# A change to a kernel

A Trainium2 kernel in raw Bass. Each change is traced through the code before it is run; then its result is given, and at the end why.

## The inputs

From the reference program:

~~~python
D_MODEL = 2048
BATCH = 1
SEQ = 256
DEPTH = 1
DEC_BATCH = 8
DEC_SEQ = 8
PAST_LEN = 256
PAGE_SIZE = 128
GLA_HEADS = 4
GLA_DK = 128
GLA_DV = 256
GLA_GATE_RANK = 16
GLA_TAU = 16.0
GLA_CHUNK = 64
GLA_WIDTH = GLA_HEADS * GLA_DV
NSA_HEADS = 16
NSA_KV = 4
NSA_GROUP = NSA_HEADS // NSA_KV
NSA_HD = 64
NSA_WIDTH = NSA_HEADS * NSA_HD
CMP_LEN = 32
CMP_STRIDE = 16
CMP_HIDDEN = 2 * NSA_HD
SEL_LEN = 64
SEL_TOPN = 16
WINDOW = 512
Q_BLOCK = 128
ROPE_THETA = 10000.0
MIX_WIDTH = GLA_WIDTH + NSA_WIDTH
D_FF = 5632
LN_EPS = 1e-5
ALPHA = (2.0 * DEPTH) ** 0.25
BETA = (8.0 * DEPTH) ** -0.25
NEG = -1e30
SPLIT_SIZES = (GLA_HEADS * GLA_DK, GLA_HEADS * GLA_DK, GLA_WIDTH, GLA_GATE_RANK, GLA_WIDTH,
               NSA_WIDTH, NSA_KV * NSA_HD, NSA_KV * NSA_HD, NSA_KV * NSA_HD, NSA_KV * NSA_HD,
               NSA_KV * NSA_HD, NSA_KV * NSA_HD, NSA_HEADS * 3)
IN_WIDTH = sum(SPLIT_SIZES)
SPLIT_POINTS = tuple(int(p) for p in np.cumsum(SPLIT_SIZES)[:-1])
~~~

The reference program's inputs, by name, type and shape:

~~~text
x_prompt: float32 [1, 256, 2048]
x_sample: float32 [8, 8, 2048]
cache_cmp_kv: float32 [1, 20, 128, 2, 4, 64]
cache_slc_kv: float32 [1, 20, 128, 2, 4, 64]
cache_win_kv: float32 [1, 8, 256, 2, 4, 64]
state_gla: float32 [1, 8, 4, 128, 256]
page_table: int32 [8, 2]
w_ffn1_in: float32 [1, 2048, 11264]
w_ffn1_out: float32 [1, 5632, 2048]
w_in: float32 [1, 2048, 5696]
w_gla_gate2: float32 [1, 16, 512]
b_gla_gate2: float32 [1, 512]
gla_norm_g: float32 [1, 256]
cmp_pos: float32 [1, 2, 32, 64]
cmp_w1: float32 [1, 2, 2048, 128]
cmp_w2: float32 [1, 2, 128, 64]
w_out: float32 [1, 2048, 2048]
w_ffn2_in: float32 [1, 2048, 11264]
w_ffn2_out: float32 [1, 5632, 2048]
ln_g: float32 [1, 3, 2048]
ln_b: float32 [1, 3, 2048]
~~~

## The kernel

This version passes the check below. Parts that the changes do not touch are left out, as marked.

~~~python
from contextlib import ExitStack
import numpy as np
import concourse.bass as bass
from concourse import mybir
from concourse.alu_op_type import AluOpType as ALU
ACT = mybir.ActivationFunctionType
F32 = mybir.dt.float32
F32R = mybir.dt.float32r
U8 = mybir.dt.uint8
I32 = mybir.dt.int32
AX = mybir.AxisListType
P = 128
D = 2048
KD = D // P
TP, NB, TS = 256, 8, 8
T = TP + NB * TS
PAST, PAGE = 256, 128
NPG = PAST // PAGE
D_FF = 5632
FT = D_FF // P
FC = 11
CH = FT // FC
GH, DV = 4, 256
NH, KV, G, HD = 16, 4, 4, 64
CL, CS = 32, 16
NC = (TP - CL) // CS + 1
# ... lines 27 to 37 left out
T_GQ, T_GK, T_GV, T_GR, T_NQ, T_KV, NT = 0, 4, 8, 16, 24, 32, 44
T_OG = 0
K_ID, K_MEAN, K_RMS, K_ROT, K_COS, K_SIN = 0, 128, 256, 384, 512, 832
K_RESET, K_CAUSAL, K_CMP, K_NEW, K_SEQ = 1152, 1472, 1984, 2016, 2064
K_ALL = 2072
def constants():
# ... lines 44 to 53 left out
    pos = np.concatenate([np.arange(TP), np.tile(PAST + np.arange(TS), NB)]).astype(np.float32)
# ... lines 55 to 69 left out
    own = np.where((n >= 8) & (n - 8 <= i % TS), 0.0, NEG)
    c[:, K_NEW:K_NEW + 16] = own
    c[:, K_NEW + 16:K_NEW + 32] = own
    c[:, K_NEW + 32:K_NEW + 48] = np.where(n < NC, 0.0, NEG)
    for b in range(NB):
        c[b * TS:(b + 1) * TS, K_SEQ + b] = 1.0
# ... lines 76 to 90 left out
class Layer:
    pass
def build(nc, A, O):
    ctx = ExitStack()
    with ctx:
        L = Layer()
        L.nc, L.A, L.O, L.ctx = nc, A, O, ctx
        L.scope = ctx
        def sem(name):
            return ctx.enter_context(nc.semaphore(name))
        def sb(name, shape, dt=F32, scope=None):
            return (scope or ctx).enter_context(nc.sbuf_tensor(name, shape, dt))
        L.sem, L.sb = sem, sb
        L.bank = [ctx.enter_context(nc.psum_tensor(f"bank{i}", [P, 512], F32)) for i in range(8)]
        L.cst = sb("cst", [P, K_ALL])
        L.lvl = sb("lvl", [P, LEVELS, T], U8)
        L.ln_g = sb("ln_g", [P, 3, KD])
        L.ln_b = sb("ln_b", [P, 3, KD])
        L.xT = sb("xT", [P, KD, T])
# ... lines 110 to 115 stand in the diff
        L.split = [sem(f"split{a}") for a in range(2)]
        L.multiplied = [sem(f"multiplied{a}") for a in range(2)]
        L.taken = [sem(f"taken{a}") for a in range(2)]
        L.added = [sem(f"added{a}") for a in range(2)]
        L.hidden_made = sem("hidden_made")
        L.cst_loaded = sem("cst_loaded")
        L.stored = sem("stored")
        L.n_stored = 0
        L.q = 0
        L.q_own = 0
        L.y = 0
# ... lines 127 to 133 stand in the diff
        with ExitStack() as mixing:
            L.kv_tok = sb("kv_tok", [P, 3, 12 * P], scope=mixing)
            L.gate_tok = sb("gate_tok", [P, 3, 48], scope=mixing)
            with ExitStack() as s:
                L.v_gla = sb("v_gla", [P, 3, GH * DV], scope=s)
                turn_projection(L)
                gla(L, s)
            with ExitStack() as s:
                L.k_cmp = sb("k_cmp", [P, NB + 1, 2, 16], scope=s)
                L.v_small = sb("v_small", [16, 3, NB + 1, 256], scope=s)
# ... lines 144 to 151 left out
        ffn(L, "ffn2", "w_ffn2_in", "w_ffn2_out")
# ... lines 153 to 155 left out
def open_operands(L, when):
    L.operands = ExitStack()
    L.xh = L.sb("xh_" + when, [P, KD, T], F32R, L.operands)
    L.xl = L.sb("xl_" + when, [P, KD, T], F32R, L.operands)
    L.wh = [L.sb(f"wh{a}_{when}", [P, KD * P], F32R, L.operands) for a in range(2)]
    L.wl = [L.sb(f"wl{a}_{when}", [P, KD * P], F32R, L.operands) for a in range(2)]
def load_inputs(L):
    nc, A, bank = L.nc, L.A, L.bank
    scope = ExitStack()
    with scope:
        x_tok = L.proj[:].rearrange("p k t -> p (k t)")[:, 0:3 * D].rearrange("p (t d) -> p t d", t=3)
        x_loaded, turned, hi_made, bank_free = (
            L.sem("x_loaded"), L.sem("x_turned"), L.sem("x_hi_made"), L.sem("x_bank_free"))
        levels = L.proj[:, 24:32].bitcast(I32)
        levels_loaded = L.sem("levels_loaded")
        ident = L.cst[:, K_ID:K_ID + P]
        with nc.Block() as block:
            @block.sync
            def _(sp):
                sp.dma_start(L.cst[:], A["consts"]).then_inc(L.cst_loaded, 16)
# ... lines 176 to 179 left out
                sp.dma_start(levels, A["levels"]).then_inc(levels_loaded, 16)
# ... lines 181 to 192 left out
            def _(pe):
                pe.wait_ge(L.cst_loaded, 7 * 16)
                pe.wait_ge(x_loaded, 32)
                for k in range(KD):
                    if k >= 4:
                        pe.wait_ge(bank_free, k - 3)
                    for t in range(3):
                        n = P if t < 2 else T - TP
                        last = pe.transpose(bank[k % 4][:, t * P:t * P + n],
                                            x_tok[0:n, t, k * P:(k + 1) * P], ident[0:n, 0:n])
                    last.then_inc(turned, 1)
            @block.scalar
            def _(act):
                for k in range(KD):
                    act.wait_ge(turned, k + 1)
                    act.activation(L.xT[:, k], bank[k % 4][:, 0:T], ACT.Copy, scale=ALPHA)
                    act.activation(L.xh[:, k], bank[k % 4][:, 0:T], ACT.Copy).then_inc(hi_made, 1)
            @block.vector
            def _(dve):
                for a in range(2):
                    for s in (L.split[a], L.multiplied[a], L.taken[a], L.added[a]):
                        dve.sem_inc(s, 1)
                dve.sem_inc(L.hidden_made, 1)
                for k in range(KD):
                    dve.wait_ge(hi_made, k + 1)
                    dve.tensor_tensor(L.xl[:, k], bank[k % 4][:, 0:T], L.xh[:, k].bitcast(F32),
                                      ALU.subtract).then_inc(bank_free, 1)
def multiply_unit(L, pe, q, a, nk, moving, first_wait=None):
    out = L.bank[a][:, 0:T]
    pe.wait_ge(L.split[a], q + 2)
    pe.wait_ge(L.taken[a], q + 1)
    hi, lo = moving
    for k in range(nk):
        if first_wait is not None:
            first_wait(k)
        w = slice(k * P, (k + 1) * P)
        pe.matmul(out, L.wh[a][:, w], hi[:, k], start=(k == 0), stop=False)
        pe.matmul(out, L.wh[a][:, w], lo[:, k], start=False, stop=False)
        last = pe.matmul(out, L.wl[a][:, w], hi[:, k], start=False, stop=(k == nk - 1))
    last.then_inc(L.multiplied[a], 1)
def split_pair(L, dve, q, landed, per, own_q, nk):
    n = nk * P
    for a in range(2):
        dve.wait_ge(landed[a], own_q * per + per)
        dve.wait_ge(L.multiplied[a], q + 1)
        dve.tensor_copy(L.wh[a][:, 0:n], L.raw[a][:, 0:n]).then_inc(L.hi[a], 1)
        dve.wait_ge(L.hi[a], q + 1)
        dve.tensor_tensor(L.wl[a][:, 0:n], L.raw[a][:, 0:n], L.wh[a][:, 0:n].bitcast(F32),
                          ALU.subtract).then_inc(L.split[a], 1)
def load_unit(L, sp, q, a, src, nk):
# ... lines 243 to 254 stand in the diff
        hl = L.sb(name + "_hl", [P, FC, T], F32R, scope)
        gate, up, hid = (L.proj[:, i] for i in range(3))
        part = [L.proj[:, 3 + a] for a in range(2)]
        product, hi_done = L.sem(name + "_product"), L.sem(name + "_hidden_hi")
# ... lines 259 to 287 stand in the diff
                        if k == FC - 1:
# ... lines 289 to 323 stand in the diff
    L.h += FT
def take_parts(L, act, part, q, y, scale):
    for a in range(2):
        act.wait_ge(L.multiplied[a], q + 2)
        act.wait_ge(L.added[a], y + 1)
        act.activation(part[a], L.bank[a][:, 0:T], ACT.Copy, scale=scale).then_inc(L.taken[a], 1)
def add_parts(L, pool, part, q, n):
    for a in range(2):
        pool.wait_ge(L.taken[a], q + 2)
        x = L.xT[:, bass.ds(n * 2 + a, 1), :]
        pool.tensor_tensor(x, x, part[a].rearrange("p (o t) -> p o t", o=1), ALU.add
                           ).then_inc(L.added[a], 1)
def rsqrt_steps(L, act, dve, var, work, done, n0, part):
    v, r, t = work[:, 0], work[:, 1], work[:, 2]
    if part == 0:
        dve.tensor_scalar(v, var, EPS, None, ALU.add).then_inc(done, 1)
    if part == 1:
        act.wait_ge(done, n0 + 1)
        act.activation(t, v, ACT.Sqrt).then_inc(done, 1)
    if part == 2:
        steps = [
            lambda: dve.reciprocal(r, t),
            lambda: dve.tensor_tensor(t, v, r, ALU.mult),
            lambda: dve.tensor_tensor(t, t, r, ALU.mult),
            lambda: dve.tensor_scalar(t, t, -0.5, 1.5, ALU.mult, ALU.add),
            lambda: dve.tensor_tensor(r, r, t, ALU.mult),
        ]
        for i, s in enumerate(steps):
            dve.wait_ge(done, n0 + 2 + i)
            s().then_inc(done, 1)
        dve.wait_ge(done, n0 + 7)
# ... lines 355 to 363 stand in the diff
        sq, z, work = L.proj[:, 0:4], L.proj[:, 4:8], L.proj[:, 8:11]
        with nc.Block() as block:
            @block.tensor
            def _(pe):
                for k in range(KD):
                    mm = pe.matmul(bank[2][:, 0:T], ones, xT[:, k], start=(k == 0), stop=(k == KD - 1))
                mm.then_inc(mean_ready, 1)
                for k in range(KD):
                    pe.wait_ge(squared, k + 1)
                    pe.matmul(bank[3][:, 0:T], ones, sq[:, k % 4], start=(k == 0),
                              stop=(k == KD - 1)).then_inc(summed, 1)
            @block.scalar
            def _(act):
                for k in range(KD):
                    act.wait_ge(centred, k + 1)
                    if k >= 4:
                        act.wait_ge(summed, k - 3)
                    act.activation(sq[:, k % 4], xT[:, k], ACT.Square).then_inc(squared, 1)
                rsqrt_steps(L, act, None, None, work, root, 0, 1)
                for k in range(KD):
                    act.wait_ge(scaled, k + 1)
                    if not last and k >= 4:
                        act.wait_ge(lo_made, k - 3)
                        act.wait_ge(kept, k - 3)
                    out = xT[:, k] if last else z[:, k % 4]
                    act.activation(out, xT[:, k], ACT.Identity, scale=L.ln_g[:, n, k:k + 1],
                                   bias=L.ln_b[:, n, k:k + 1]).then_inc(shifted, 1)
                    if not last:
                        act.wait_ge(shifted, k + 1)
                        act.activation(L.xh[:, k], z[:, k % 4], ACT.Copy).then_inc(hi_made, 1)
            @block.vector
            def _(dve):
                dve.wait_ge(mean_ready, 1)
                for k in range(KD):
                    dve.tensor_tensor(xT[:, k], xT[:, k], bank[2][:, 0:T], ALU.subtract
                                      ).then_inc(centred, 1)
                dve.wait_ge(summed, KD)
                rsqrt_steps(L, None, dve, bank[3][:, 0:T], work, root, 0, 0)
                rsqrt_steps(L, None, dve, None, work, root, 0, 2)
                def lo(k):
                    dve.wait_ge(hi_made, k + 1)
                    dve.tensor_tensor(L.xl[:, k], z[:, k % 4], L.xh[:, k].bitcast(F32), ALU.subtract
                                      ).then_inc(lo_made, 1)
                for k in range(KD):
                    dve.tensor_tensor(xT[:, k], xT[:, k], work[:, 1], ALU.mult).then_inc(scaled, 1)
# ... lines 409 to 414 left out
            def _(pool):
                if not last:
                    for k in range(KD):
                        pool.wait_ge(shifted, k + 1)
                        pool.tensor_scalar(xT[:, k], z[:, k % 4], ALPHA, None, ALU.mult
                                           ).then_inc(kept, 1)
def projection(L):
# ... lines 422 to 428 left out
    q0, own0 = L.q, L.q_own
# ... lines 430 to 433 left out
    scope = ExitStack()
    with scope:
        w_small = L.sb("w_small", [P, KD, 80], scope=scope)
        cleared = L.sem("w_small_cleared")
        with nc.Block() as block:
            @block.sync
            def _(sp):
                sp.wait_ge(cleared, 1)
# ... lines 442 to 449 left out
                with sp.Fori(0, 2) as h:
                    with sp.Fori(0, 2) as gg:
                        for a in range(2):
                            sp.wait_ge(L.split[a], h * 2 + gg + (q0 + 12 + 1))
# ... lines 454 to 468 left out
            def _(pe):
# ... lines 470 to 473 left out
                for k in range(KD):
                    mm = pe.matmul(L.bank[2][0:80, 0:T], w_small[:, k], L.xT[:, k],
# ... lines 476 to 491 left out
def turn_projection(L):
    nc, A, O, bank, proj = L.nc, L.A, L.O, L.bank, L.proj
    roped = [T_NQ + i for i in range(8)] + [T_KV + i for i in (0, 1, 4, 5, 8, 9)]
    NR = len(roped)
    ident = L.cst[:, K_ID:K_ID + P]
    rotated, by_cos, by_sin, rope_done = (L.sem("rope_" + s) for s in ("rotated", "cos", "sin", "done"))
    turned, turned_out = L.sem("turned"), L.sem("turned_out")
    L.kv_stored = L.sem("kv_stored")
    jobs = [("v", t, n) for t in range(3) for n in range(2)] + \
           [("kv", t, n) for t in range(3) for n in range(3)] + [("g", t, 0) for t in range(3)]
    with ExitStack() as scope:
        xc = L.sb("rope_xc", [P, 2, T], scope=scope)
        xs = L.sb("rope_xs", [P, 2, T], scope=scope)
        with nc.Block() as block:
            @block.tensor
            def _(pe):
# ... lines 508 to 512 left out
                for i, (what, t, n) in enumerate(jobs):
# ... lines 514 to 517 left out
                    rows = P if t < 2 else T - TP
                    b = bank[2 + i % 4]
                    if what == "g":
                        mm = pe.transpose(b[0:rows, 0:48], L.gate[0:48, t * P:t * P + rows],
                                          ident[0:48, 0:48])
                    else:
                        base = (T_GV if what == "v" else T_KV) + 4 * n
                        for j in range(4):
                            mm = pe.transpose(b[0:rows, j * P:(j + 1) * P],
# ... lines 527 to 529 left out
            def _(act):
                for i, (what, t, n) in enumerate(jobs):
                    act.wait_ge(turned, i + 1)
                    rows = P if t < 2 else T - TP
# ... lines 534 to 558 left out
            def _(sp):
# ... lines 560 to 563 left out
                for t in range(3):
                    for n, what in enumerate(("cmp", "slc", "win")):
                        sp.wait_ge(turned_out, 6 + 3 * t + n + 1)
                        if t < 2:
                            dst = O[what + "_p"][0, 0, t * P:(t + 1) * P].rearrange("r s k d -> r (s k d)")
                            src = L.kv_tok[:, t, n * 512:(n + 1) * 512]
                            sp.dma_start(dst, src).then_inc(L.kv_stored, 16)
                        elif what != "win":
                            dst = O[what + "_s"][0].rearrange("b t s k d -> (b t) (s k d)")
                            sp.dma_start(dst, L.kv_tok[0:64, 2, n * 512:(n + 1) * 512]
                                         ).then_inc(L.kv_stored, 16)
                        else:
                            for b in range(NB):
                                dst = O["win_s"][0, b, PAST - TS:PAST].rearrange("t s k d -> t (s k d)")
# ... lines 578 to 581 left out
    def __init__(self, eng, sem):
        self.eng, self.sem, self.n = eng, sem, 0
# ... lines 584 to 588 left out
def gla(L, s):
    nc, A, O, bank, proj = L.nc, L.A, L.O, L.bank, L.proj
    TT = GH * T
    NS = NB * TS
# ... lines 593 to 595 left out
    B = L.sb("decay", [P, GH, T], scope=s)
# ... lines 597 to 604 left out
    ident = L.cst[:, K_ID:K_ID + P]
    w_loaded = L.sem("gla_w_loaded")
    logit, biased, dve_s, act_s, pool_s = (L.sem("gla_" + x) for x in
                                           ("logit", "biased", "dve", "act", "pool"))
# ... lines 609 to 652 left out
    with nc.Block() as block:
# ... lines 654 to 707 left out
        def _(pe):
            for lv in range(LEVELS + 1):
# ... lines 710 to 713 left out
                for h in range(GH):
# ... lines 715 to 718 left out
                    if lv == LEVELS:
                        mm = pe.matmul(b[:, 0:P], kl[:, h, 0:P], ql[:, h, P:TP], start=True, stop=True)
                    else:
                        for t in range(3 if lv <= 3 else 2):
                            rows = P if t < 2 else NS
                            c = slice(t * P, t * P + rows)
                            mm = pe.matmul(b[0:rows, c], kl[:, h, c], ql[:, h, c], start=True, stop=True)
                    mm.then_inc(scored, 1)
    decayed, eb_made, q_in, k_out, turned, k_tok_made, o_ready, o_taken = (
        L.sem("gla_o_" + x) for x in ("decayed", "eb", "q_in", "k_out", "turned", "k_tok", "ready", "taken"))
    v_made, st_mult, st_made, sp_ready, sp_taken, joined, squared, ms_ready = (
# ... lines 730 to 741 left out
    with nc.Block() as block:
# ... lines 743 to 777 left out
        def _(act):
# ... lines 779 to 782 left out
            for t in range(3):
                rows = P if t < 2 else NS
# ... lines 785 to 796 left out
        def _(sp):
# ... lines 798 to 810 left out
            sp.dma_start(O["gla_p"][0, 0].rearrange("h k v -> k h v"), s_prompt[:]).then_inc(L.stored, 16)
# ... lines 812 to 816 left out
        def _(pe):
            pe.wait_ge(k_out, 1)
            for t in range(3):
                rows = P if t < 2 else NS
                for h in range(GH):
                    mm = pe.transpose(bank[t][0:rows, h * P:(h + 1) * P], KL[:, h, t * P:t * P + rows], ident)
                mm.then_inc(turned, 1)
# ... lines 824 to 854 left out
            for h in range(GH):
                for t in range(2):
                    mm = pe.matmul(bank[h // 2][:, (h % 2) * DV:(h % 2 + 1) * DV],
                                   k_tok[:, t, h * P:(h + 1) * P], L.v_gla[:, t, h * DV:(h + 1) * DV],
                                   start=(t == 0), stop=(t == 1))
                if h % 2:
                    mm.then_inc(sp_ready, 1)
            pe.wait_ge(squared, 1)
            pe.wait_ge(st_made, GH * NB)
            for h in range(GH):
                for c in range(2):
                    mm = pe.matmul(ms_bank[h][:, 0:T], L.cst[:, K_RMS:K_RMS + P], sq[:, 2 * h + c],
                                   start=(c == 0), stop=(c == 1))
            mm.then_inc(ms_ready, 1)
    v, r, t = QL, KL, att
    nd, na, silu = L.sem("gla_n_dve"), L.sem("gla_n_root"), L.sem("gla_n_silu")
    with nc.Block() as block:
        @block.scalar
        def _(act):
            act.wait_ge(nd, GH)
            act.activation(t, v, ACT.Sqrt).then_inc(na, 1)
            act.activation(sq[:], proj[:, T_GR:T_GR + 2 * GH], ACT.Silu).then_inc(silu, 1)
        @block.vector
        def _(dve):
# ... lines 879 to 891 left out
                ch(dve.tensor_tensor(og[:, n], og[:, n], r[:, n // 2], ALU.mult))
            ch.settle()
            dve.wait_ge(silu, 1)
            for n in range(2 * GH):
                ch(dve.scalar_tensor_tensor(out=proj[:, T_OG + n], in0=og[:, n], scalar=norm_g[:, n % 2:n % 2 + 1],
                                            in1=sq[:, n], op0=ALU.mult, op1=ALU.mult))
            ch.settle()
def compress(L, s):
    nc, A, O, bank = L.nc, L.A, L.O, L.bank
# ... lines 901 to 994 stand in the diff
                for kv in range(KV):
                    mm = pe.matmul(bank[6 + b % 2][0:NC, kv * HD:(kv + 1) * HD], hid[1][:, b, kv],
                                   w2[:, 1], start=True, stop=True)
# ... lines 998 to 1025 stand in the diff
                            bank[0][:, 0:NQ * 2 * NC].rearrange("p (b k n) -> p b k n", b=NQ, k=2)
                            ).then_inc(done, 1)
            for b in range(NQ):
                dve.wait_ge(v_ready, b + 1)
                dve.tensor_copy(L.v_small[0:NC, 2, b], bank[6 + b % 2][0:NC, 0:256]).then_inc(done, 1)
def attention(L, s):
    nc, A, O, bank, proj = L.nc, L.A, L.O, L.bank, L.proj
    mix = proj[:, T_NQ:T_NQ + 8]
    ident = L.cst[:, K_ID:K_ID + P]
    S = [L.sb(f"scores{i}", [P, 2, GW], scope=s) for i in range(2)]
    S_cmp = [L.sb(f"scores_cmp{i}", [P, 16], scope=s) for i in range(2)]
    PR = [L.sb(f"probs{i}", [P, 2, GW], scope=s) for i in range(3)]
    PR_cmp = [L.sb(f"probs_cmp{i}", [P, 16], scope=s) for i in range(3)]
    PT = [L.sb(f"probs_turned{i}", [P, 7, P], scope=s) for i in range(2)]
# ... lines 1040 to 1047 stand in the diff
    NP_, NI = len(items), len(items) + NB
    turns = []
    for i in range(NI):
        if NP_ <= i + 3 < NI:
# ... lines 1052 to 1058 stand in the diff
        L.sem("att_" + x) for x in ("scored", "masked", "maxed", "exped", "summed", "weighed", "turned",
                                    "taken", "out_ready", "out_taken", "filled"))
    def width(i):
        return GW if i >= NP_ else (items[i][3] + 1) * P
# ... lines 1063 to 1070 stand in the diff
                if b >= 5:
                    sp.wait_ge(out_ready, NP_ + b - 4)
                for g in range(NPG):
                    page = sp.value_load(table[0:1, b * NPG + g:b * NPG + g + 1], min_val=0,
                                         max_val=A["cache_slc_kv"].shape[1] - 1)
                    slc = A["cache_slc_kv"][0, bass.ds(page, 1)].rearrange("o r s k d -> (o r) s (k d)")
                    win = A["cache_win_kv"][0, b, g * P:(g + 1) * P].rearrange("r s k d -> r s (k d)")
                    for n, src in enumerate((slc, win)):
                        sp.dma_start(past_k[b % 2][:, n, g], src[:, 0]).then_inc(k_in[b % 2], 16)
                        sp.dma_start(past_v[b % 5][:, n, g], src[:, 1]).then_inc(v_in[b % 5], 16)
        @block.tensor
        def _(pe):
            def scores(i):
                if i >= 2:
                    pe.wait_ge(masked, 2 * (i - 1))
                main, small = bank[i % 2], bank[2 + i % 2]
                if i < NP_:
                    p, a, g, qt = items[i]
                    w = width(i)
                    r = slice(a * HD, (a + 1) * HD)
                    qT = proj[r, T_NQ + 4 * p + g, qt * P:(qt + 1) * P]
                    for n in range(2):
                        pe.matmul(main[:, n * w:(n + 1) * w], qT, proj[r, T_KV + 4 + 4 * n + p, 0:w],
                                  start=True, stop=True)
                    pe.matmul(small[:, 32:48], qT, L.k_cmp[r, NB, p], start=True, stop=True).then_inc(scored, 1)
                    return
                b = i - NP_
                pe.wait_ge(taken, 2 * turn_no[-1 - b] + 2)
                pe.wait_ge(filled, 6)
                c = TP + b * TS
                for p in range(2):
                    o = slice(64 * p, 64 * p + 64)
                    qT = q_s[:, p, b].rearrange("p a c -> p (a c)")
                    for n in range(2):
                        pe.matmul(main[o, n * 256:(n + 1) * 256], qT, KT[b % 2][:, n, p], start=True, stop=True)
                        pe.matmul(small[o, 16 * n:16 * n + 16], qT, proj[:, T_KV + 4 + 4 * n + p, c - TS:c + TS],
                                  start=True, stop=True)
                    mm = pe.matmul(small[o, 32:48], qT, L.k_cmp[:, b, p], start=True, stop=True)
                mm.then_inc(scored, 1)
            def turn(x):
                if turn_no[x]:
                    pe.wait_ge(taken, 2 * turn_no[x])
                if x < 0:
                    b = -1 - x
                    pe.wait_ge(k_in[b % 2], 64 * (b // 2 + 1))
                    for n in range(2):
                        for p in range(2):
                            for g in range(NPG):
                                mm = pe.transpose(bank[4 + n][:, p * PAST + g * P:p * PAST + (g + 1) * P],
                                                  past_k[b % 2][:, n, g, p * P:(p + 1) * P], ident)
                    mm.then_inc(turned, 1)
# ... lines 1122 to 1124 left out
                chunks = min(width(x), PAST) // P
# ... lines 1126 to 1132 left out
                pe.transpose(bank[5][0:16, 2 * P:3 * P], PR_cmp[x % 3][:], ident).then_inc(turned, 1)
            def outputs(i):
                pe.wait_ge(taken, 2 * turn_no[i] + 2)
# ... lines 1136 to 1139 left out
                if i < NP_:
                    p, a, g, qt = items[i]
                    kv = 2 * p + a
                    o = o_bank[a * HD:(a + 1) * HD, 0:P]
                    chunks = width(i) // P
# ... lines 1145 to 1154 left out
                for p in range(2):
# ... lines 1156 to 1160 left out
                    for n in range(3):
                        mm = pe.matmul(o, L.v_small[:, n, b, p * P:(p + 1) * P], pt[0:16, 4 + n, q],
# ... lines 1163 to 1175 left out
        def _(dve):
# ... lines 1177 to 1195 left out
            def take_scores(i):
                sc, scc, st = S[i % 2], S_cmp[i % 2], stat[i % 3]
                main, small = bank[i % 2], bank[2 + i % 2]
# ... lines 1199 to 1304 left out
    q0, y0 = L.q, L.y
    hi_made, lo_made = L.sem("mix_hi"), L.sem("mix_lo")
    NP = KD // 2
    scope = ExitStack()
    with scope:
        part = [L.proj[:, T_GR + a] for a in range(2)]
# ... lines 1311 to 1352 left out
    nc, O, bank = L.nc, L.O, L.bank
    turned, taken = L.sem("y_turned"), L.sem("y_taken")
    y_out = [L.sem(f"y_out{i}") for i in range(2)]
    ident = L.cst[:, K_ID:K_ID + P]
# ... lines 1357 to 1397 left out
_OUTS = [("y_p", (1, TP, D)), ("y_s", (NB, TS, D)),
# ... lines 1399 to 1408 left out
    A = {n: nc.dram_tensor("in_" + n, a.shape, mybir.dt.from_np(a.dtype), kind="ExternalInput").ap()
         for n, a in arrays.items()}
    O = {n: nc.dram_tensor("out_" + n, shape, F32, kind="ExternalOutput").ap() for n, shape in _OUTS}
# ... lines 1412 to 1414 left out
~~~

## The check

Each version is built for the chip and then run in the instruction-level simulator with its race detector on. The run must end, and the outputs must be finite and agree with the reference within bounds. A version can fail by a data race, a semaphore race, a deadlock, NaN or inf, wrong values, a read of memory that it has not written, or a refusal by the build. The simulator fills memory that was never written with NaN and refuses most reads of bytes that still belong to an earlier tile.

## Change 1, to the kernel above

~~~diff
--- before.py
+++ after.py
@@ -110,6 +110,9 @@
         L.raw = [sb(f"raw{a}", [P, KD * P]) for a in range(2)]
         L.proj = sb("proj", [P, NT, T])
         L.gate = sb("gate", [P, T])
+        L.hid = [sb(f"cmp_hid{n}", [P, NB + 1, KV, NC]) for n in range(2)]
+        L.cmp_bias = sb("cmp_bias", [P, 2])
+        L.table = sb("table", [1, NB * NPG], I32)
         L.loaded = [sem(f"loaded{a}") for a in range(2)]
         L.mixw_loaded = [sem(f"mixw_loaded{a}") for a in range(2)]
         L.hi = [sem(f"hi{a}") for a in range(2)]
@@ -127,7 +130,7 @@
         L.h = 0
         open_operands(L, "before")
         load_inputs(L)
-        ffn(L, "ffn1", "w_ffn1_in", "w_ffn1_out")
+        ffn(L, "ffn1", "w_ffn1_in", "w_ffn1_out", side=SampleBlocks(L))
         layer_norm(L, 0)
         projection(L)
         L.operands.close()
@@ -243,12 +246,121 @@
     sp.wait_ge(L.split[a], q + 1)
     sp.dma_start(L.raw[a][:, 0:nk * P].rearrange("p (k n) -> p k n", n=P), src
                  ).then_inc(L.loaded[a], 16)
-def ffn(L, name, w_in, w_out):
+class SampleBlocks:
+    def __init__(self, L):
+        self.L = L
+        flat = L.proj[:].rearrange("p k t -> p (k t)")
+        self.R = flat[:, 5120:9216].rearrange("p (b k m) -> p b k m", b=NB, k=KV)
+        self.w1 = flat[:, 9216:11264].rearrange("p (l m) -> p l m", m=P)
+        self.rows = [flat[:, 11264 + 512 * i:11776 + 512 * i].rearrange("p (k a d) -> p k a d", k=KV, a=2)
+                     for i in range(4)]
+        self.pos = flat[0:32, 13312:13440]
+        self.posT = flat[:, 13440:13472]
+        self.rows_in = [L.sem(f"blocks_rows_in{i}") for i in range(4)]
+        self.w_in, self.table_in, self.pos_in = (L.sem("blocks_" + x) for x in ("w_in", "table_in", "pos_in"))
+        self.turned, self.taken, self.hidden, self.acted, self.pos_turned, self.pos_taken = (
+            L.sem("blocks_" + x) for x in ("turned", "taken", "hidden", "acted", "pos_turned", "pos_taken"))
+        self.biased, self.bias_taken = L.sem("blocks_biased"), L.sem("blocks_bias_taken")
+    def load_w1(self, sp, n):
+        L = self.L
+        if n:
+            sp.wait_ge(self.hidden, 1)
+        sp.dma_start(self.w1, L.A["cmp_w1"][0, n].rearrange("(l p) m -> p l m", p=P)).then_inc(self.w_in, 16)
+    def sync_start(self, sp, c):
+        L = self.L
+        if c == 0:
+            sp.dma_start(L.table[:], L.A["page_table"].rearrange("b p -> (b p)").unsqueeze(0)
+                         ).then_inc(self.table_in, 16)
+            sp.dma_start(self.pos, L.A["cmp_pos"][0].rearrange("s (l a) d -> (s l) (a d)", a=2)
+                         ).then_inc(self.pos_in, 16)
+            self.load_w1(sp, 0)
+            sp.wait_ge(self.table_in, 16)
+        if c:
+            sp.wait_ge(self.turned, 4 * c)
+        for j in range(4 * c, 4 * c + 4):
+            n, b = j // NB, j % NB
+            for g in range(NPG):
+                page = sp.value_load(L.table[0:1, b * NPG + g:b * NPG + g + 1], min_val=0,
+                                     max_val=L.A["cache_cmp_kv"].shape[1] - 1)
+                src = L.A["cache_cmp_kv"][0, bass.ds(page, 1), :, n].rearrange("o (m a) k d -> (o m) a k d", a=2)
+                for r in range(2):
+                    sp.dma_start(self.rows[j % 4][g * 64:(g + 1) * 64, :, r], src[:, r]
+                                 ).then_inc(self.rows_in[j % 4], 16)
+    def sync_middle(self, sp, c):
+        if c == 2:
+            self.load_w1(sp, 1)
+    def tensor_middle(self, pe, c):
+        L = self.L
+        ident = L.cst[:, K_ID:K_ID + P]
+        if c == 0:
+            pe.wait_ge(self.pos_in, 16)
+            pe.transpose(L.bank[6][:, 0:32], self.pos, ident[0:32, 0:32]).then_inc(self.pos_turned, 1)
+        for j in range(4 * c, 4 * c + 4):
+            pe.wait_ge(self.rows_in[j % 4], 64 * (c + 1))
+            if c:
+                pe.wait_ge(self.taken, j - 3)
+            for kv in range(KV):
+                mm = pe.transpose(L.bank[2 + j % 4][:, kv * P:(kv + 1) * P],
+                                  self.rows[j % 4][:, kv].rearrange("p a d -> p (a d)"), ident)
+            mm.then_inc(self.turned, 1)
+    def tensor_end(self, pe, c):
+        if c % 2 == 0:
+            return
+        L, n, LT = self.L, c // 2, CL // 2
+        pe.wait_ge(self.w_in, 16 * (n + 1))
+        pe.wait_ge(self.pos_taken, 1)
+        if n:
+            pe.wait_ge(self.acted, 1)
+            pe.wait_ge(self.bias_taken, 1)
+        for l in range(LT):
+            mm = pe.matmul(L.bank[7][:, 0:1], self.w1[:, l], self.posT[:, n * LT + l:n * LT + l + 1],
+                           start=(l == 0), stop=(l == LT - 1))
+        mm.then_inc(self.biased, 1)
+        pe.wait_ge(self.taken, NB * (n + 1))
+        for l in range(LT):
+            mm = pe.matmul(L.bank[6][:, 0:NB * KV * NC], self.w1[:, l],
+                           self.R[:, :, :, l:l + 8 * (NC - 1) + 1:8].rearrange("p b k n -> p (b k) n"),
+                           start=(l == 0), stop=(l == LT - 1))
+        mm.then_inc(self.hidden, 1)
+    def scalar_middle(self, act, c):
+        L = self.L
+        if c == 0:
+            act.wait_ge(self.pos_turned, 1)
+            act.activation(self.posT, L.bank[6][:, 0:32], ACT.Copy).then_inc(self.pos_taken, 1)
+        for j in range(4 * c, 4 * c + 4):
+            act.wait_ge(self.turned, j + 1)
+            if j == NB:
+                act.wait_ge(self.hidden, 1)
+            act.activation(self.R[:, j % NB].rearrange("p k m -> p (k m)"), L.bank[2 + j % 4][:], ACT.Copy
+                           ).then_inc(self.taken, 1)
+    def scalar_end(self, act, c):
+        if c % 2 == 0:
+            return
+        L, n = self.L, c // 2
+        act.wait_ge(self.biased, n + 1)
+        act.activation(L.cmp_bias[:, n:n + 1], L.bank[7][:, 0:1], ACT.Copy).then_inc(self.bias_taken, 1)
+        act.wait_ge(self.bias_taken, n + 1)
+        act.wait_ge(self.hidden, n + 1)
+        act.activation(L.hid[n][:, 0:NB].rearrange("p b k n -> p (b k n)"), L.bank[6][:, 0:NB * KV * NC],
+                       ACT.Gelu_apprx_tanh, bias=L.cmp_bias[:, n:n + 1]).then_inc(self.acted, 1)
+def ffn(L, name, w_in, w_out, side=None):
     nc = L.nc
     wi = L.A[w_in][0].rearrange("(k p) n -> p k n", p=P)
     wo = L.A[w_out][0].rearrange("(c k p) n -> p (c k) n", p=P, k=FC)
     q0, own0, y0, h0 = L.q, L.q_own, L.y, L.h
     per = FC + KD // 2
+    def chunks(eng, start, middle, end, first, second):
+        if side is None:
+            with eng.Fori(0, CH) as c:
+                first(c)
+                second(c)
+            return
+        for c in range(CH):
+            for work, stage in ((start, None), (None, first), (middle, None), (None, second), (end, None)):
+                if work:
+                    work(eng, c)
+                if stage:
+                    stage(c)
     scope = ExitStack()
     with scope:
         hh = L.sb(name + "_hh", [P, FC, T], F32R, scope)
@@ -259,29 +371,34 @@
         with nc.Block() as block:
             @block.sync
             def _(sp):
-                with sp.Fori(0, CH) as c:
+                def first(c):
                     with sp.Fori(0, FC) as f:
                         for a in range(2):
-                            load_unit(L, sp, c * per + f + q0, a,
-                                      wi[:, :, bass.ds(c * (FC * P) + f * P + a * D_FF, P)], KD)
+                            load_unit(L, sp, f + (c * per + q0), a,
+                                      wi[:, :, bass.ds(f * P + (c * (FC * P) + a * D_FF), P)], KD)
+                def second(c):
                     with sp.Fori(0, KD // 2) as n:
                         for a in range(2):
-                            load_unit(L, sp, c * per + n + (FC + q0), a,
+                            load_unit(L, sp, n + (c * per + (FC + q0)), a,
                                       wo[:, bass.ds(c * FC, FC), bass.ds(n * (2 * P) + a * P, P)], FC)
+                chunks(sp, side and side.sync_start, side and side.sync_middle, None, first, second)
             @block.vector
             def _(dve):
-                with dve.Fori(0, CH) as c:
+                def first(c):
                     with dve.Fori(0, FC) as f:
-                        split_pair(L, dve, c * per + f + q0, L.loaded, 16, c * per + f + own0, KD)
+                        split_pair(L, dve, f + (c * per + q0), L.loaded, 16, f + (c * per + own0), KD)
+                def second(c):
                     with dve.Fori(0, KD // 2) as n:
-                        split_pair(L, dve, c * per + n + (FC + q0), L.loaded, 16,
-                                   c * per + n + (FC + own0), FC)
+                        split_pair(L, dve, n + (c * per + (FC + q0)), L.loaded, 16,
+                                   n + (c * per + (FC + own0)), FC)
+                chunks(dve, None, None, None, first, second)
             @block.tensor
             def _(pe):
-                with pe.Fori(0, CH) as c:
+                def first(c):
                     with pe.Fori(0, FC) as f:
                         for a in range(2):
-                            multiply_unit(L, pe, c * per + f + q0, a, KD, (L.xh, L.xl))
+                            multiply_unit(L, pe, f + (c * per + q0), a, KD, (L.xh, L.xl))
+                def second(c):
                     def hidden_there(k):
                         if k == 0:
                             pe.wait_ge(L.hidden_made, c * FC + (FC + h0))
@@ -289,35 +406,39 @@
                             pe.wait_ge(L.hidden_made, c * FC + (FC + h0 + 1))
                     with pe.Fori(0, KD // 2) as n:
                         for a in range(2):
-                            multiply_unit(L, pe, c * per + n + (FC + q0), a, FC, (hh, hl),
+                            multiply_unit(L, pe, n + (c * per + (FC + q0)), a, FC, (hh, hl),
                                           hidden_there if a == 0 else None)
+                chunks(pe, None, side and side.tensor_middle, side and side.tensor_end, first, second)
             @block.scalar
             def _(act):
-                with act.Fori(0, CH) as c:
+                def first(c):
                     with act.Fori(0, FC) as f:
-                        act.wait_ge(L.multiplied[0], c * per + f + (q0 + 2))
-                        act.wait_ge(L.hidden_made, c * FC + f + (h0 + 1))
+                        act.wait_ge(L.multiplied[0], f + (c * per + (q0 + 2)))
+                        act.wait_ge(L.hidden_made, f + (c * FC + (h0 + 1)))
                         act.activation(gate, L.bank[0][:, 0:T], ACT.Silu).then_inc(L.taken[0], 1)
-                        act.wait_ge(L.multiplied[1], c * per + f + (q0 + 2))
+                        act.wait_ge(L.multiplied[1], f + (c * per + (q0 + 2)))
                         act.activation(up, L.bank[1][:, 0:T], ACT.Copy).then_inc(L.taken[1], 1)
+                def second(c):
                     with act.Fori(0, KD // 2) as n:
-                        take_parts(L, act, part, c * per + n + (FC + q0), c * (KD // 2) + n + y0, 0.5)
+                        take_parts(L, act, part, n + (c * per + (FC + q0)), n + (c * (KD // 2) + y0), 0.5)
+                chunks(act, None, side and side.scalar_middle, side and side.scalar_end, first, second)
             @block.gpsimd
             def _(pool):
-                with pool.Fori(0, CH) as c:
+                def first(c):
                     with pool.Fori(0, FC) as f:
-                        pool.wait_ge(L.taken[0], c * per + f + (q0 + 2))
-                        pool.wait_ge(L.taken[1], c * per + f + (q0 + 2))
+                        pool.wait_ge(L.taken[0], f + (c * per + (q0 + 2)))
+                        pool.wait_ge(L.taken[1], f + (c * per + (q0 + 2)))
                         pool.tensor_tensor(hid, gate, up, ALU.mult).then_inc(product, 1)
-                        pool.wait_ge(product, c * FC + f + 1)
-                        pool.tensor_copy(hh[:, bass.ds(f, 1), :], hid.rearrange("p (o t) -> p o t", o=1)
-                                         ).then_inc(hi_done, 1)
-                        pool.wait_ge(hi_done, c * FC + f + 1)
-                        pool.tensor_tensor(hl[:, bass.ds(f, 1), :], hid.rearrange("p (o t) -> p o t", o=1),
-                                           hh[:, bass.ds(f, 1), :].bitcast(F32), ALU.subtract
-                                           ).then_inc(L.hidden_made, 1)
+                        pool.wait_ge(product, f + (c * FC + 1))
+                        one = hid.rearrange("p (o t) -> p o t", o=1)
+                        pool.tensor_copy(hh[:, bass.ds(f, 1), :], one).then_inc(hi_done, 1)
+                        pool.wait_ge(hi_done, f + (c * FC + 1))
+                        pool.tensor_tensor(hl[:, bass.ds(f, 1), :], one, hh[:, bass.ds(f, 1), :].bitcast(F32),
+                                           ALU.subtract).then_inc(L.hidden_made, 1)
+                def second(c):
                     with pool.Fori(0, KD // 2) as n:
-                        add_parts(L, pool, part, c * per + n + (FC + q0), n)
+                        add_parts(L, pool, part, n + (c * per + (FC + q0)), n)
+                chunks(pool, None, None, None, first, second)
     L.q += CH * per
     L.q_own += CH * per
     L.y += CH * KD // 2
@@ -355,9 +476,9 @@
 def layer_norm(L, n):
     nc, bank, xT = L.nc, L.bank, L.xT
     last = n == 2
-    mean_ready, centred, squared, summed, root, scaled, shifted, hi_made, lo_made, kept, warm = (
+    mean_ready, centred, squared, summed, root, scaled, shifted, hi_made, lo_made, kept = (
         L.sem(f"ln{n}_{s}") for s in ("mean", "centred", "squared", "summed", "root", "scaled",
-                                     "shifted", "hi", "lo", "kept", "warm"))
+                                     "shifted", "hi", "lo", "kept"))
     ones = L.cst[:, K_MEAN:K_MEAN + P]
     scope = ExitStack()
     with scope:
@@ -901,94 +1022,60 @@
     NQ = NB + 1
     LT = CL // 2
     ident = L.cst[:, K_ID:K_ID + P]
-    rows = [L.sb(f"cmp_rows{i}", [P, 2, KV, 2, HD], scope=s) for i in range(2)]
-    R = [L.sb(f"cmp_turned{n}", [P, NQ, KV, P], scope=s) for n in range(2)]
+    hid, bias = L.hid, L.cmp_bias
+    rows = L.sb("cmp_rows", [P, 2, KV, 2, HD], scope=s)
+    R = L.sb("cmp_turned", [P, 2, KV, P], scope=s)
     w1 = [L.raw[n][:].rearrange("p (l m) -> p l m", m=P) for n in range(2)]
     w2 = L.sb("cmp_w2", [P, 2, HD], scope=s)
-    pos = L.sb("cmp_pos_rows", [32, P], scope=s)
-    posT = L.sb("cmp_pos_cols", [P, 32], scope=s)
-    bias = L.sb("cmp_bias", [P, 2], scope=s)
-    hid = [L.sb(f"cmp_hid{n}", [P, NQ, KV, NC], scope=s) for n in range(2)]
-    table = L.sb("table", [1, NB * NPG], I32, scope=s)
     scratch = nc.dram_tensor("gate_scratch", [NB * TS, 48], F32, kind="Internal").ap()
-    w_in, table_in, gate_out, small_in = (L.sem("cmp_" + x) for x in ("w", "table", "gate", "small"))
-    rows_in = [L.sem(f"cmp_rows_in{i}") for i in range(2)]
-    taken = [L.sem(f"cmp_taken{n}") for n in range(2)]
-    turned, cleared, pos_turned, pos_taken, biased, bias_taken, hidden, acted, k_ready, v_ready, done = (
-        L.sem("cmp_" + x) for x in ("turned", "cleared", "pos_turned", "pos_taken", "biased",
-                                    "bias_taken", "hidden", "acted", "k", "v", "done"))
+    w_in, rows_in, gate_out, small_in = (L.sem("cmp_" + x) for x in ("w", "rows_in", "gate", "small"))
+    turned, taken, cleared, hidden, acted, k_ready, v_ready, done = (
+        L.sem("cmp_" + x) for x in ("turned", "taken", "cleared", "hidden", "acted", "k", "v", "done"))
     with nc.Block() as block:
         @block.sync
         def _(sp):
-            sp.dma_start(table[:], A["page_table"].rearrange("b p -> (b p)").unsqueeze(0)).then_inc(table_in, 16)
-            sp.dma_start(pos[:], A["cmp_pos"][0].rearrange("s (l a) d -> (s l) (a d)", a=2)).then_inc(w_in, 16)
+            for g in range(NPG):
+                src = O["cmp_p"][0, 0, g * PAGE:(g + 1) * PAGE].rearrange("(m a) s k d -> m a (s k) d", a=2)
+                dst = rows[g * 64:(g + 1) * 64].rearrange("m s k a d -> m (s k) a d")
+                for r in range(2):
+                    sp.dma_start(dst[:, :, r], src[:, r]).then_inc(rows_in, 16)
             for n in range(2):
+                sp.dma_start(w2[:, n], A["cmp_w2"][0, n]).then_inc(w_in, 16)
                 sp.dma_start(w1[n], A["cmp_w1"][0, n].rearrange("(l p) m -> p l m", p=P)).then_inc(w_in, 16)
-                sp.dma_start(w2[:, n], A["cmp_w2"][0, n]).then_inc(w_in, 16)
             sp.dma_start(scratch, L.gate_tok[0:64, 2]).then_inc(gate_out, 16)
-            sp.wait_ge(table_in, 16)
-            for b in range(NQ):
-                if b >= 2:
-                    sp.wait_ge(turned, 2 * (b - 1))
-                for g in range(NPG):
-                    dst = rows[b % 2][g * 64:(g + 1) * 64].rearrange("m s k a d -> m (s k) a d")
-                    if b < NB:
-                        page = sp.value_load(table[0:1, b * NPG + g:b * NPG + g + 1], min_val=0,
-                                             max_val=A["cache_cmp_kv"].shape[1] - 1)
-                        src = A["cache_cmp_kv"][0, bass.ds(page, 1)].rearrange(
-                            "o (m a) s k d -> (o m) a (s k) d", a=2)
-                    else:
-                        src = O["cmp_p"][0, 0, g * PAGE:(g + 1) * PAGE].rearrange("(m a) s k d -> m a (s k) d", a=2)
-                    for r in range(2):
-                        sp.dma_start(dst[:, :, r], src[:, r]).then_inc(rows_in[b % 2], 16)
             sp.wait_ge(cleared, 2)
+            for g, what in ((0, "slc_s"), (1, "win_s")):
+                src = O[what][0, :, (PAST - TS if g else 0):(PAST if g else TS), 1]
+                sp.dma_start(L.v_small[8:16, g, 0:NB], src.rearrange("b t k d -> t b (k d)")
+                             ).then_inc(small_in, 16)
             sp.wait_ge(gate_out, 16)
-            for b in range(NB):
-                for g, what in ((0, "slc_s"), (1, "win_s")):
-                    src = O[what][0, b, (PAST - TS if g else 0):(PAST if g else TS), 1]
-                    sp.dma_start(L.v_small[8:16, g, b], src.rearrange("t k d -> t (k d)")
-                                 ).then_inc(small_in, 16)
             with nc.allow_non_contiguous_dma(reason="gates by (head, token)"):
                 for h in range(NH):
                     sp.dma_start(L.gate_rows[h * TS:(h + 1) * TS],
                                  scratch[:, 3 * h:3 * h + 3].rearrange("(b t) r -> t b r", t=TS)
                                  ).then_inc(small_in, 16)
-            sp.wait_ge(small_in, 16 * (2 * NB + NH))
+            sp.wait_ge(small_in, 16 * (2 + NH))
         @block.tensor
         def _(pe):
-            pe.wait_ge(w_in, 16 * 5)
-            pe.transpose(bank[6][:, 0:32], pos[:], ident[0:32, 0:32]).then_inc(pos_turned, 1)
-            pe.wait_ge(pos_taken, 1)
+            pe.wait_ge(rows_in, 64)
             for n in range(2):
-                for l in range(LT):
-                    mm = pe.matmul(bank[7][:, n:n + 1], w1[n][:, l], posT[:, n * LT + l:n * LT + l + 1],
-                                   start=(l == 0), stop=(l == LT - 1))
-            mm.then_inc(biased, 1)
-            for b in range(NQ):
-                pe.wait_ge(rows_in[b % 2], 32 * NPG * (b // 2 + 1))
-                for n in range(2):
-                    if b >= 1:
-                        pe.wait_ge(taken[n], b)
-                    for kv in range(KV):
-                        mm = pe.transpose(bank[n][:, kv * P:(kv + 1) * P], rows[b % 2][:, n, kv].rearrange("p a d -> p (a d)"), ident)
-                    mm.then_inc(turned, 1)
+                for kv in range(KV):
+                    mm = pe.transpose(bank[n][:, kv * P:(kv + 1) * P],
+                                      rows[:, n, kv].rearrange("p a d -> p (a d)"), ident)
+                mm.then_inc(turned, 1)
+            pe.wait_ge(w_in, 64)
             for n in range(2):
-                pe.wait_ge(taken[n], NQ)
-            for n in range(2):
-                for l in range(LT):
-                    pe.matmul(bank[2 + n][:, 0:NB * KV * NC], w1[n][:, l],
-                              R[n][:, 0:NB, :, l:l + 8 * (NC - 1) + 1:8].rearrange("p b k n -> p (b k) n"),
-                              start=(l == 0), stop=(l == LT - 1))
+                pe.wait_ge(taken, n + 1)
                 for l in range(LT):
                     mm = pe.matmul(bank[4 + n][:, 0:KV * NC], w1[n][:, l],
-                                   R[n][:, NB, :, l:l + 8 * (NC - 1) + 1:8], start=(l == 0), stop=(l == LT - 1))
+                                   R[:, n, :, l:l + 8 * (NC - 1) + 1:8], start=(l == 0), stop=(l == LT - 1))
                 mm.then_inc(hidden, 1)
+            pe.wait_ge(acted, 1)
+            for a in range(2):
+                mm = pe.matmul(bank[0][a * HD:(a + 1) * HD, 0:NQ * 2 * NC], w2[:, 0], hid[0][:, :, a:KV:2, :],
+                               start=True, stop=True)
+            mm.then_inc(k_ready, 1)
             pe.wait_ge(acted, 2)
-            for a in range(2):
-                mm = pe.matmul(bank[0][a * HD:(a + 1) * HD, 0:NQ * 2 * NC], w2[:, 0],
-                               hid[0][:, :, a:KV:2, :].rearrange("p b k n -> p b k n"), start=True, stop=True)
-            mm.then_inc(k_ready, 1)
-            pe.wait_ge(acted, 4)
             for b in range(NQ):
                 if b >= 2:
                     pe.wait_ge(done, b)
@@ -998,28 +1085,17 @@
                 mm.then_inc(v_ready, 1)
         @block.scalar
         def _(act):
-            act.wait_ge(pos_turned, 1)
-            act.activation(posT[:], bank[6][:, 0:32], ACT.Copy).then_inc(pos_taken, 1)
-            for i in range(0, 2 * NQ, 2):
-                act.wait_ge(turned, i + 1)
-                act.activation(R[0][:, i // 2].rearrange("p k m -> p (k m)"), bank[0][:], ACT.Copy
-                               ).then_inc(taken[0], 1)
-            act.wait_ge(bias_taken, 1)
+            for n in range(2):
+                act.wait_ge(turned, n + 1)
+                act.activation(R[:, n].rearrange("p k m -> p (k m)"), bank[n][:], ACT.Copy).then_inc(taken, 1)
             for n in range(2):
                 act.wait_ge(hidden, n + 1)
-                act.activation(hid[n][:, 0:NB].rearrange("p b k n -> p (b k n)"), bank[2 + n][:, 0:NB * KV * NC],
-                               ACT.Gelu_apprx_tanh, bias=bias[:, n:n + 1]).then_inc(acted, 1)
                 act.activation(hid[n][:, NB].rearrange("p k n -> p (k n)"), bank[4 + n][:, 0:KV * NC],
                                ACT.Gelu_apprx_tanh, bias=bias[:, n:n + 1]).then_inc(acted, 1)
         @block.vector
         def _(dve):
             dve.memset(L.k_cmp[:], 0.0).then_inc(cleared, 1)
             dve.memset(L.v_small[:], 0.0).then_inc(cleared, 1)
-            dve.wait_ge(biased, 1)
-            dve.tensor_copy(bias[:], bank[7][:, 0:2]).then_inc(bias_taken, 1)
-            for i in range(1, 2 * NQ, 2):
-                dve.wait_ge(turned, i + 1)
-                dve.tensor_copy(R[1][:, i // 2].rearrange("p k m -> p (k m)"), bank[1][:]).then_inc(taken[1], 1)
             dve.wait_ge(k_ready, 1)
             dve.wait_ge(cleared, 2)
             dve.tensor_copy(L.k_cmp[:, :, :, 0:NC],
@@ -1040,8 +1116,8 @@
     stat = [L.sb(f"stat{i}", [P, 5, 3], scope=s) for i in range(3)]
     past_k = [L.sb(f"past_rows_k{i}", [P, 2, NPG, 256], scope=s) for i in range(2)]
     past_v = [L.sb(f"past_rows_v{i}", [P, 2, NPG, 256], scope=s) for i in range(5)]
-    KT = [L.sb(f"past_k{i}", [P, 2, 2, PAST], scope=s) for i in range(2)]
-    table = L.sb("table2", [1, NB * NPG], I32, scope=s)
+    KT = [L.raw[i][:, 0:4 * PAST].rearrange("p (n a k) -> p n a k", n=2, a=2) for i in range(2)]
+    table = L.table
     q_s = proj[:, T_KV:T_KV + 4].rearrange("p k t -> p (k t)")[:, 0:2 * NB * 2 * G * TS].rearrange(
         "p (h b a c) -> p h b a c", h=2, b=NB, a=2)
     items = [(p, a, g, qt) for qt in range(2) for p in range(2) for g in range(G) for a in range(2)]
@@ -1052,7 +1128,6 @@
             turns.append(-1 - (i + 3 - NP_))
         turns.append(i)
     turn_no = {x: n for n, x in enumerate(turns)}
-    table_in = L.sem("att_table")
     k_in = [L.sem(f"past_k_in{i}") for i in range(2)]
     v_in = [L.sem(f"past_v_in{i}") for i in range(5)]
     scored, masked, maxed, exped, summed, weighed, turned, taken, out_ready, out_taken, filled = (
@@ -1063,8 +1138,6 @@
     with nc.Block() as block:
         @block.sync
         def _(sp):
-            sp.dma_start(table[:], A["page_table"].rearrange("b p -> (b p)").unsqueeze(0)).then_inc(table_in, 16)
-            sp.wait_ge(table_in, 16)
             for b in range(NB):
                 if b >= 2:
                     sp.wait_ge(turned, turn_no[-1 - (b - 2)] + 1)
~~~

### Trace

1. Hunks in order.
- `build`: adds persistent `L.hid` (two [P,9,4,15]), `L.cmp_bias`, `L.table`; `ffn1` gets `side=SampleBlocks(L)`.
- `SampleBlocks`: views of `L.proj` (R, w1, four rows, pos, posT), 15 semaphores, banks 2–7, work on sync, tensor and scalar.
- `ffn`: bodies become `first(c)` and `second(c)`; c is a Python int with `side`, a `Fori` register without it. Index expressions are regrouped.
- `layer_norm`: the semaphore `warm` goes.
- `compress`: only the prompt block remains; banks 0, 1, 4, 5, 6, 7; `taken`, `rows_in`, `acted` recounted; v_small loads merged.
- `attention`: `KT` becomes views of `L.raw`; `table = L.table`, its load and wait removed.

2. SBUF space at the ffn peak, in bytes per partition. cst 8288; ln_g and ln_b 384; xT 20480; raw 16384; proj 44·320·4 = 56320; gate 1280; xh and xl 40960; wh and wl 32768; hh and hl 28160. These give 205024. `lvl` is LEVELS·320 and LEVELS is not printed; the staging view `L.proj[:, 24:32]` has 8 slots, which suggests 8, so 2560 and a total of 207584. The change adds 4320 + 8 + 64 = 4392, giving 211976. The Trainium skill gives 224 − 16, about 208 KiB (about 212,800 bytes), so about 800 bytes remain. It fits, narrowly, unless the builder reserves more than that. `attention` drops two 4096-byte KT buffers and gains 4392 persistent bytes, a net saving. The `gla` total cannot be formed from the printed lines.

3. Do the views in proj collide? ffn uses slots 0–4, flat 0–1600. R is 5120–9216 (8·4·128 = 4096), w1 9216–11264 (16·128), rows 11264–13312, pos 13312–13440, posT 13440–13472; proj ends at 14080. They are disjoint. The load block used flat 0–6144 and 7680–10240, but in an earlier `nc.Block`. `layer_norm` takes slots 0–10 in a later one.

4. Row loads. j runs 0–15, n = j//8, b = j%8. Each j issues 2 pages × 2 parities = 4 DMAs, 64 on `rows_in[j % 4]`, once per c, and PE waits `64 * (c + 1)`. Can a later DMA fill an earlier count? Chunk c starts after `sp.wait_ge(self.turned, 4 * c)`, and those transposes came after their own full row waits, so each threshold needs every DMA of its slot. The same wait protects the overwritten rows. The source (m a) k d, sliced by r, is [64,4,64]; the destination `[:, :, r]` is [64,4,64]. Page stride 128·512 equals 64 times the m stride of 1024, so `(o m)` merges. The table is waited on before `value_load`.

5. Banks 2–5. For j = 4, PE waits `taken >= 1`, meaning j = 0 was copied; for j = 7, 4; for j = 15, 12. Scalar copies j after `turned >= j + 1`. Each bank changes hands correctly, and ffn's own matmuls use banks 0 and 1 only.

6. R reuse: at j = 8 scalar waits `hidden >= 1`, incremented by the last n = 0 matmul, so j = 8–15 overwrite R after its reads. The hidden matmul for n waits `taken >= 8` or 16. The strided view l:l+113:8 ends at 127 for l = 15, 15 columns; 32·15 = 480 fp32 fits one bank.

7. w1: the second load is at c = 2 after `hidden >= 1`, when both the bias and hidden matmuls of n = 0 have read it. `w_in` is 16, then 32; the second increment is issued only after PE passed the first wait, so no ambiguity arises.

8. Banks 6 and 7. Bank 6 carries the pos transpose, copied under `pos_turned` and released by `pos_taken`, which PE awaits. At n = 1 PE waits `acted >= 1` for bank 6 and `bias_taken >= 1` for bank 7. Scalar waits `biased >= n + 1`, then its own `bias_taken >= n + 1` before using the bias, so the same-engine read after write is ordered. All good.

9. Is there a cycle? Chunk order on each engine is start, first, middle, second, end.
- At c = 0, SP issues rows, then weights; PE finishes first, transposes, and scalar copies after its own first. PE second then waits on hidden chunks that gpsimd makes from scalar's first.
- At c = 1, PE end waits `taken >= 8`, supplied by scalar middle, which is ahead of scalar second. Scalar end then waits for PE end.
- At c = 2, SP middle waits `hidden >= 1`, from PE end of c = 1, needing only earlier loads.
- At c = 3, SP start waits turned 12, produced by PE middle of c = 2; PE end has `w_in` 32.
Every wait points to earlier work, so no deadlock appears.

10. Regrouped ffn indices: `f + (c * per + q0)` equals the old sum, as do the `ds` offsets. For `ffn2`, `side and side.x` is None and the c loop is a `Fori` as before. With Python c, `product` waits reach c·11 + f + 1, matching its cumulative increments.

11. Compress counts. 4 prompt DMAs give `rows_in` 64; w1 and w2 for two n give `w_in` 64. `taken` rises to 2; the matmul for n waits n + 1, and bank 0 is rewritten for k only after `taken >= 2` and `acted >= 1`. That acted value is the prompt part of hid[0]; its sample part was written in ffn1 and an earlier block ended between. V waits `acted >= 2`. `bias` was written in ffn1, both columns. The removed waits, among them `bias_taken`, `pos_taken`, `table_in` and the odd `taken[1]`, were all for deleted or moved work. No `kv_stored` wait was among them; whether the store of `cmp_p` is awaited before rests on left-out lines.

12. v_small: source b t (k d) permuted to t b (k d) is [8,8,256], destination `[8:16, g, 0:NB]` is [8,8,256], after `cleared >= 2`. Two DMAs plus 16 gate DMAs make `16 * (2 + NH)`, the value awaited. The gates still follow `gate_out`.

13. KT in `L.raw`: 4·256 = 1024 of 2048 columns. Do the compress weights still live there? Their matmuls end in the previous block. The printed attention sync queue loads only past_k and past_v; other queues of attention, and where `mixw_loaded` is raised, are left out. `KT[b % 2][:, n, p]` gives [P,256] as before. `L.table` was filled and awaited on sync in ffn1 and nobody rewrites it.

14. Builder limits: semaphores change by +15 − 3 − 7 − 1 = +4, against the 256 on the core, of which some are reserved. `value_load` on sync rises from 32 to 48 calls; how registers are released is not shown, so some doubt stays. Names `table` and `cmp_hid` are used once each.

15. Forecast: no fault follows from the printed lines. The riskiest new access is scalar overwriting R at j = 8, closed by `act.wait_ge(self.hidden, 1)`; SBUF is tight, with under 1 KiB left. The version is expected to pass, with a build refusal as the main residual risk.

Verdict before the run: it passes the check (chance of passing: 81 in 100).

### Result

The version passed the check.

## Why change 1 passed

A near version was refused by the build:

~~~text
AssertionError: ran out of SBUF while allocating tensor past_k1 (dt.float32[128, 2, 2, 256]); need 4096B, have 3456B (base=225888, top=229344)
  line 1485, in kernel: build(nc, A, O)
  line 151, in build: attention(L, s2)
  line 1119, in attention: KT = [L.sb(f"past_k{i}", [P, 2, 2, PAST], scope=s) for i in range(2)]
  line 102, in sb: return (scope or ctx).enter_context(nc.sbuf_tensor(name, shape, dt))
~~~

From that version to this one:

~~~diff
--- before.py
+++ after.py
@@ -477,7 +477,7 @@
     nc, bank, xT = L.nc, L.bank, L.xT
     last = n == 2
-    mean_ready, centred, squared, summed, root, scaled, shifted, hi_made, lo_made, kept, warm = (
+    mean_ready, centred, squared, summed, root, scaled, shifted, hi_made, lo_made, kept = (
         L.sem(f"ln{n}_{s}") for s in ("mean", "centred", "squared", "summed", "root", "scaled",
-                                     "shifted", "hi", "lo", "kept", "warm"))
+                                     "shifted", "hi", "lo", "kept"))
     ones = L.cst[:, K_MEAN:K_MEAN + P]
     scope = ExitStack()
@@ -1117,5 +1117,5 @@
     past_k = [L.sb(f"past_rows_k{i}", [P, 2, NPG, 256], scope=s) for i in range(2)]
     past_v = [L.sb(f"past_rows_v{i}", [P, 2, NPG, 256], scope=s) for i in range(5)]
-    KT = [L.sb(f"past_k{i}", [P, 2, 2, PAST], scope=s) for i in range(2)]
+    KT = [L.raw[i][:, 0:4 * PAST].rearrange("p (n a k) -> p n a k", n=2, a=2) for i in range(2)]
     table = L.table
     q_s = proj[:, T_KV:T_KV + 4].rearrange("p k t -> p (k t)")[:, 0:2 * NB * 2 * G * TS].rearrange(
~~~

The place most likely to break is `attention`'s SBUF space. The change makes `L.hid`, `L.cmp_bias` and `L.table` permanent: 4320 + 8 + 64 = 4392 bytes per partition. The first two formerly lived in `compress`'s scope, and the third replaces `attention`'s own `table2`.

The near version still allocated `KT` with `L.sb(f"past_k{i}", ...)`. Its message names the second of these tensors: 4096 bytes needed, 229344 − 225888 = 3456 left, so 640 short. In this version `KT` is `L.raw[i][:, 0:4 * PAST]`, 1024 of 2048 fp32 columns, which asks for no new space and leaves 3456 + 4096 = 7552 bytes at the point where `KT` was allocated. The rule, that allocations must end below the top, comes from the message. Removing `warm` also separates the versions; a semaphore takes no SBUF, so it does not bear on the printed message.

The reuse is safe against the printed users: `compress` reads its weights from `L.raw` in an earlier `nc.Block`.

Inside ffn1, the riskiest overwrite is `self.R` at j = 8. `act.wait_ge(self.hidden, 1)` holds it until the last n = 0 matmul has read the eight old blocks. A version without that wait was not run.

On a chip. No chip run of this version is shown, and a pass in the simulator leaves that open.

The trace in hindsight. The forecast was right. 

Steps 2 and 13 decided it: step 2 saw that `attention` "drops two 4096-byte KT buffers", and step 13 checked the reuse of `L.raw`. The recount agrees: 8192 + 64 bytes leave `attention` against 4392 permanent ones, a saving of 3864. Step 2 did not foresee that `attention` would run out without this.

Its ffn sum, 211976, rests on a guessed LEVELS of 8. The pass settles that ffn fits, and also the doubt about registers in step 14. Step 11 on `cmp_p` and step 13 on `mixw_loaded` rested on left-out lines; the pass shows no race there in the simulator.

To carry over. When buffers move from an inner scope to the whole kernel, recheck the space of every later scope, since each now carries them. When a buffer becomes a view of an older one, find the older one's last reader.
